# A change to a kernel

A Trainium2 kernel in raw Bass. Each change is traced through the code before it is run; then its result is given, and at the end why.

## The inputs

From the reference program:

~~~python
D_MODEL = 1024
BATCH = 1
SEQ = 256
DEPTH = 2
N_MIXERS = 3
BLOCK = 128
RMS_EPS = 1e-6
SWA_HEADS = 16
SWA_KV_HEADS = 2
SWA_HEAD_DIM = 64
SWA_WINDOW = 128
REL_BUCKETS = 32
REL_MAX_DIST = 128
SB_HEADS = 16
SB_HEAD_DIM = 64
MLA_HEADS = 16
MLA_NOPE_DIM = 64
MLA_ROPE_DIM = 32
MLA_V_DIM = 64
MLA_Q_RANK = 384
MLA_KV_RANK = 256
ROPE_THETA = 10000.0
FFN_DIM = 2816
N_EXPERTS = 8
TOP_K = 2
EXPERT_DIM = 3584
kernel_name = 'hybrid_swa_stickbreak_mla_moe_trunk'
_drawn_inputs = setup_inputs
def setup_inputs(seed: int = 0) -> dict:
    key = jax.random.key(seed)
    ks = jax.random.split(key, 24)
    f32 = jnp.float32
    nA, nB, nC = _n_layers_of(0), _n_layers_of(1), _n_layers_of(2)
    n_dense, n_moe = len(range(0, DEPTH, 2)), len(range(1, DEPTH, 2))
    def w(k, shape, fan_in):
        return jax.random.normal(k, shape, f32) * (fan_in ** -0.5)
    def gain(k, shape):
        return 1.0 + 0.02 * jax.random.normal(k, shape, f32)
    qkv_a = (SWA_HEADS + 2 * SWA_KV_HEADS) * SWA_HEAD_DIM
    mla_down = MLA_Q_RANK + MLA_KV_RANK + MLA_ROPE_DIM
    return {
        'x': jax.random.normal(ks[0], (BATCH, SEQ, D_MODEL), f32),
        'rel_bias': 0.5 * jax.random.normal(ks[1], (REL_BUCKETS, SWA_HEADS), f32),
        'attn_norm': gain(ks[2], (DEPTH, D_MODEL)),
        'ffn_norm': gain(ks[3], (DEPTH, D_MODEL)),
        'final_norm': gain(ks[4], (D_MODEL,)),
        'swa_w_qkv': w(ks[5], (nA, D_MODEL, qkv_a), D_MODEL),
        'swa_b_qkv': 0.02 * jax.random.normal(ks[6], (nA, qkv_a), f32),
        'swa_sinks': 0.5 * jax.random.normal(ks[7], (nA, SWA_HEADS), f32),
        'swa_w_o': w(ks[8], (nA, SWA_HEADS * SWA_HEAD_DIM, D_MODEL), SWA_HEADS * SWA_HEAD_DIM),
        'sb_w_qkv': w(ks[9], (nB, D_MODEL, 3 * SB_HEADS * SB_HEAD_DIM), D_MODEL),
        'sb_w_o': w(ks[10], (nB, SB_HEADS * SB_HEAD_DIM, D_MODEL), SB_HEADS * SB_HEAD_DIM),
        'mla_w_down': w(ks[11], (nC, D_MODEL, mla_down), D_MODEL),
        'mla_q_norm': gain(ks[12], (nC, MLA_Q_RANK)),
        'mla_w_uq': w(ks[13], (nC, MLA_Q_RANK, MLA_HEADS * (MLA_NOPE_DIM + MLA_ROPE_DIM)), MLA_Q_RANK),
        'mla_kv_norm': gain(ks[14], (nC, MLA_KV_RANK)),
        'mla_w_ukv': w(ks[15], (nC, MLA_KV_RANK, MLA_HEADS * (MLA_NOPE_DIM + MLA_V_DIM)), MLA_KV_RANK),
        'mla_w_o': w(ks[16], (nC, MLA_HEADS * MLA_V_DIM, D_MODEL), MLA_HEADS * MLA_V_DIM),
        'ffn_w_gate': w(ks[17], (n_dense, D_MODEL, FFN_DIM), D_MODEL),
        'ffn_w_up': w(ks[18], (n_dense, D_MODEL, FFN_DIM), D_MODEL),
        'ffn_w_down': w(ks[19], (n_dense, FFN_DIM, D_MODEL), FFN_DIM),
        'moe_router': w(ks[20], (n_moe, D_MODEL, N_EXPERTS), D_MODEL),
        'moe_w_gate': w(ks[21], (n_moe, N_EXPERTS, D_MODEL, EXPERT_DIM), D_MODEL),
        'moe_w_up': w(ks[22], (n_moe, N_EXPERTS, D_MODEL, EXPERT_DIM), D_MODEL),
        'moe_w_down': w(ks[23], (n_moe, N_EXPERTS, EXPERT_DIM, D_MODEL), EXPERT_DIM),
    }
def setup_inputs(seed=0):
    import zlib
    import numpy as np
    out = dict(_drawn_inputs(seed))
    spreads = {}
    factors = {'final_norm': 2.872, 'swa_sinks': 5.349}
    for name, (base, spread) in spreads.items():
        noise = np.random.default_rng([zlib.crc32(name.encode()), seed]).standard_normal(out[name].shape)
        drawn = base * np.exp(spread * noise) if base else spread * noise
        out[name] = __import__('jax').numpy.asarray(drawn.astype(out[name].dtype))
    for name, factor in factors.items():
        out[name] = (out[name] * factor).astype(out[name].dtype)
    return out
~~~

## The kernel

This version passes the check below. Parts that the changes do not touch are left out, as marked.

~~~python
from contextlib import ExitStack
import numpy as np
import concourse.bass as bass
from concourse import mybir
F32 = mybir.dt.float32
F32R = mybir.dt.float32r
I32 = mybir.dt.int32
ALU = mybir.AluOpType
ACT = mybir.ActivationFunctionType
AX = mybir.AxisListType
P = 128
SEQ, D = 256, 1024
TB = SEQ // P
DT = D // P
HALF = 512
DH = D // HALF
# ... lines 17 to 39 left out
HALF_T = DT // 2
RAW = 7
SPLIT = 3
# ... lines 43 to 81 left out
N_MOE = AT["moe"]
MOE_UNITS = len(ENDS) - N_MOE
assert MOE_UNITS % RAW == 0 and MOE_UNITS % SPLIT == 0
COUNTS = [(2 if n < N_MOE else 1) * (key is None) for n, key in enumerate(ENDS)]
COUNTED = np.cumsum(COUNTS).tolist()
MOE_COUNTED = COUNTED[-1] - COUNTED[N_MOE - 1]
# ... lines 88 to 132 left out
def plan():
# ... lines 134 to 142 left out
    u.use(("R", 0), 1)
# ... lines 144 to 175 left out
    u.use(("R", 1), 7)
# ... lines 177 to 186 left out
        for dh in range(DH):
# ... lines 188 to 194 left out
    u.use(("R", 2), 0)
# ... lines 196 to 206 left out
    for dh in range(DH):
# ... lines 208 to 210 left out
    u.use("logits", 5)
    u.use("places", 0)
# ... lines 213 to 224 left out
    for dh in range(DH):
# ... lines 226 to 237 left out
class Steps:
    def __init__(self, engine, sem):
        self.engine, self.sem, self.n, self.i, self.each = engine, sem, 0, None, 0
    def mark(self, instruction):
        instruction.then_inc(self.sem, 1)
        self.n += 1
    def settle(self):
        self.engine.wait_ge(self.sem, self.n if self.i is None else self.i * self.each + self.n)
# ... lines 246 to 249 left out
def build(nc, a):
    ctx = ExitStack()
    with ctx:
# ... lines 253 to 256 left out
        raw = [sb(f"raw{n}", [P, HALF_T, HALF]) for n in range(RAW)]
        high = [sb(f"high{n}", [P, HALF_T, HALF], F32R) for n in range(SPLIT)]
        low = [sb(f"low{n}", [P, HALF_T, HALF], F32R) for n in range(SPLIT)]
# ... lines 260 to 291 left out
        rstd = sb("rstd", [P, len(NORMS), TB])
# ... lines 293 to 314 left out
        before = consts[:, C_BEFORE:C_BEFORE + P]
# ... lines 316 to 368 left out
        raw_full = [sem(f"raw_full{n}") for n in range(RAW)]
        high_done = sem("high_done")
        low_done = sem("low_done")
# ... lines 372 to 402 left out
        root_ready = sem("root_ready")
        h_ready = sem("h_ready")
# ... lines 405 to 433 left out
        dve_steps = sem("dve_steps")
# ... lines 435 to 454 left out
        def used(eng, n, i=None):
# ... lines 456 to 458 left out
            elif n < N_MOE:
# ... lines 460 to 462 left out
        def through(n, i):
            return n + 1 if i is None else i * MOE_UNITS + (n + 1)
        narrow = {AT["kv0"] + n: 2 * KV * HD for n in range(2)}
        for kind in ("gate", "up"):
            for n in range(2):
                narrow[AT[("ffn", kind, FFN_BLOCKS - 1)] + n] = FFN - (FFN_BLOCKS - 1) * HALF
        def make_high(act, n, i=None):
            r = n % RAW
            value = 16 * (n // RAW + 1)
            act.wait_ge(raw_full[r], value if i is None else i * (16 * MOE_UNITS // RAW) + value)
            if n >= SPLIT:
                used(act, n - SPLIT, i)
            c = narrow.get(n, HALF)
            nc.scalar.copy(high[n % SPLIT][:, :, 0:c], raw[r][:, :, 0:c]).then_inc(high_done, 1)
        def make_high_halves(act, n):
            r, c = n % RAW, narrow.get(n, HALF)
            act.wait_ge(raw_full[r], 16)
            for part, signal in ((0, half_high), (1, high_done)):
                tiles = slice(part * HALF_T // 2, (part + 1) * HALF_T // 2)
                nc.scalar.copy(high[n % SPLIT][:, tiles, 0:c], raw[r][:, tiles, 0:c]).then_inc(signal, 1)
        def make_low_halves(dve, n, halves):
            r, c = n % RAW, narrow.get(n, HALF)
            for part, made, signal in ((0, half_high, half_low), (1, high_done, low_done)):
                dve.wait_ge(made, halves if part == 0 else n + 1)
                tiles = slice(part * HALF_T // 2, (part + 1) * HALF_T // 2)
                nc.vector.tensor_tensor(low[n % SPLIT][:, tiles, 0:c], raw[r][:, tiles, 0:c],
                                        high[n % SPLIT][:, tiles, 0:c].bitcast(F32), ALU.subtract).then_inc(signal, 1)
        def make_low(dve, n, i=None):
            dve.wait_ge(high_done, through(n, i))
            c = narrow.get(n, HALF)
            nc.vector.tensor_tensor(low[n % SPLIT][:, :, 0:c], raw[n % RAW][:, :, 0:c],
                                    high[n % SPLIT][:, :, 0:c].bitcast(F32), ALU.subtract).then_inc(low_done, 1)
        def make_low_half(dve, n, part):
            dve.wait_ge(high_done, through(n, None))
            tiles = slice(part * HALF_T // 2, (part + 1) * HALF_T // 2)
            ins = nc.vector.tensor_tensor(low[n % SPLIT][:, tiles, :], raw[n % RAW][:, tiles, :],
                                          high[n % SPLIT][:, tiles, :].bitcast(F32), ALU.subtract)
            if part == 1:
                ins.then_inc(low_done, 1)
        def hidden(b):
            if b < FFN_BLOCKS - 1:
                return hid_high[:, :], hid_low[:, :]
            return [t[:, HALF_T:HALF_T + HALF // SEQ, :].rearrange("p t s -> p (t s)") for t in (inT_high, inT_low)]
        def by_tiles(slot):
            return slot[:, :, :].rearrange("p t (c n) -> p (t c) n", c=2)
        def by_rows(slot):
            return slot[:, :, :].rearrange("p (t c) n -> p t (c n)", c=DH)
        def probabilities(engine, g):
            s = score[g % 3]
            for tb, c0, c1 in ((1, 0, 2 * P), (0, 2 * P, 3 * P)):
                inv = inverse[:, g % 3, tb, :].unsqueeze(2).to_broadcast([P, GROUP, c1 - c0])
                ins = engine.tensor_tensor(s[:, :, c0:c1], s[:, :, c0:c1], inv, ALU.mult)
            ins.then_inc(probs_ready[g], 1)
        def half_of(b):
            return slice(b % 2 * HALF, (b % 2 + 1) * HALF)
        block = ctx.enter_context(nc.Block())
        @block.sync
        def _(sp):
            for tb in range(TB):
                sp.dma_start(x[:, tb, :], a["x"][0, tb * P:(tb + 1) * P, :]).then_inc(x_loaded[tb], 16)
            def load(n, dst, src, i=None):
                if i is not None or n >= RAW:
                    sp.wait_ge(low_done, through(n - RAW, i))
                sp.dma_start(dst, src).then_inc(raw_full[n % RAW], 16)
            def row_half(n, w, k, c0, c1, i=None):
                r0 = k * HALF_T * P
                load(n, raw[n % RAW][:, :, 0:c1 - c0],
                     w[r0:r0 + HALF_T * P, c0:c1].rearrange("(t p) n -> p t n", p=P), i)
            def columns(n, w, c0, c1, i=None):
                for k in range(2):
                    row_half(n + k, w, k, c0, c1, i)
            def deep_half(n, w, lo):
                load(n, by_tiles(raw[n % RAW]), w[:, lo:lo + SEQ].rearrange("(t p) n -> p t n", p=P))
            def deep_columns(n, w, c0):
                for c in range(2):
                    deep_half(n + c, w, c0 + c * SEQ)
            def quarters(n, w, c0):
                for k in range(2):
                    for dh in range(DH):
                        m, r0, lo = n + DH * k + dh, k * HALF_T * P, c0 + dh * HALF
                        load(m, raw[m % RAW][:, :, :],
                             w[r0:r0 + HALF_T * P, lo:lo + HALF].rearrange("(t p) n -> p t n", p=P))
            def rows(n, w, r0, r1, i=None):
                for k in range((r1 - r0) // (2 * P)):
                    lo = r0 + 2 * k * P
                    load(n + k, by_rows(raw[(n + k) % RAW]), w[lo:lo + 2 * P, :].rearrange("(t p) n -> p t n", p=P), i)
# ... lines 549 to 588 left out
            for tb in range(TB):
                for dh in range(DH):
# ... lines 591 to 596 left out
                    cols = slice(dh * HALF, (dh + 1) * HALF)
# ... lines 598 to 600 left out
        def _(pool):
# ... lines 602 to 604 left out
            nc.gpsimd.affine_select(out=ident, in_=ones[:, :], compare_op=ALU.is_equal, fill=0.0, base=0, pattern=[[-1, P]],
# ... lines 606 to 617 left out
            for n in range(2):
                heads = slice(n * H // 2, (n + 1) * H // 2)
# ... lines 620 to 636 left out
            for tb in range(TB):
                pool.wait_ge(h_ready, (tb + 1) * DH)
                rows = slice(tb * P, (tb + 1) * P)
# ... lines 640 to 659 left out
        def _(act):
# ... lines 661 to 673 left out
            def split_to(n):
                while highs[0] <= n:
                    make_high(act, highs[0])
                    highs[0] += 1
            def squares(tb, dh):
                cols = slice(dh * HALF, (dh + 1) * HALF)
# ... lines 680 to 796 left out
            for kind, b in block_order(FFN_BLOCKS):
                if kind == "gate" and whole_depth(("ffn", kind, b)):
                    for c in range(2):
                        split_to(AT[("ffn", kind, b)] + c + SPLIT)
                        act.wait_ge(gate_scaled, 2 * (b - 1) + c + 1)
                        cols = slice(c * HALF, (c + 1) * HALF)
# ... lines 803 to 805 left out
                if kind == "gate":
                    for c in range(2 if b < FFN_BLOCKS - 1 else 1):
                        taken(act, ("fg", b, c))
                        cols = slice(c * HALF, (c + 1) * HALF)
# ... lines 810 to 820 left out
            def log_one_plus_exp(b):
                act.wait_ge(clamped_ready, b + 1)
                steps.mark(nc.scalar.activation(soft[b % 2], soft[b % 2], ACT.Exp))
                steps.settle()
# ... lines 825 to 855 left out
            split_to(N_MOE)
# ... lines 857 to 859 left out
            norm(3, added("wo1"), lambda: routed_part(1), lambda: split_to(N_MOE + 1))
            routed_part(3)
            nc.scalar.preload_act_table(ACT.Exp)
            split_to(N_MOE + 1)
            split_to(N_MOE + SPLIT - 1)
# ... lines 865 to 871 left out
            def item(i, last):
# ... lines 873 to 876 left out
                def split_to(n):
                    while done[0] <= (min(n, MOE_UNITS - 1) if last else n):
                        make_high(act, N_MOE + done[0], i)
                        done[0] += 1
                for kind, b in block_order(BLOCKS):
                    n = end(("moe", kind, b)) - N_MOE
# ... lines 883 to 926 left out
        def _(dve):
            V = nc.vector
            steps = Steps(dve, dve_steps)
            lows = [0]
            def split_to(n):
                while lows[0] <= n:
                    make_low(dve, lows[0])
                    lows[0] += 1
            def add_to_x(key, tb, dh, i=None, scale=None):
                b = full(dve, key, i)
                part = x[:, tb, dh * HALF:(dh + 1) * HALF]
                if scale is None:
                    ins = V.tensor_tensor(part, part, b, ALU.add)
                else:
                    ins = V.scalar_tensor_tensor(part, b, scale, part, ALU.mult, ALU.add)
                freed(ins, key)
                return ins
            def routed_part(j):
                b = full(dve, ("xT", j))
                freed(V.tensor_copy(routed[:, 2 * j:2 * j + 2, :].rearrange("p t s -> p (t s)"), b), ("xT", j))
            def norm(k, name=None, unit=None):
                def inverse_root(tb, sums):
                    dve.wait_ge(sumsq_ready, sums)
                    V.tensor_tensor(total_sq[:, tb:tb + 1], sumsq[:, tb, 0:1], sumsq[:, tb, 1:2],
                                    ALU.add).then_inc(total_sq_ready, 1)
                    dve.wait_ge(root_ready, TB * k + tb + 1)
                    steps.mark(V.reciprocal(rstd[:, k, tb:tb + 1], root[:, tb:tb + 1]))
                def scaled(tb, halves=range(DH)):
                    for dh in halves:
                        cols = slice(dh * HALF, (dh + 1) * HALF)
                        V.scalar_tensor_tensor(h[:, tb, cols], x[:, tb, cols], rstd[:, k, tb:tb + 1], gain_row[:, cols],
                                               ALU.mult, ALU.mult).then_inc(h_ready, 1)
                before = len(NORM_ORDER) * k
                for n, (tb, dh) in enumerate(NORM_ORDER):
                    if name is not None:
                        if unit is not None:
                            split_to(unit)
                        if n == len(NORM_ORDER) - 1:
                            inverse_root(0, before + n)
                        add_to_x((name, dh, tb), tb, dh)
                if name is None:
                    inverse_root(0, before + len(NORM_ORDER) - 1)
                dve.wait_ge(gain_loaded, 16 * (k - LATE + 1))
                steps.settle()
                if k == 3:
                    routed_part(0)
                    scaled(0, (0,))
# ... lines 974 to 980 stand in the diff
                scaled(1)
            inputs = [0]
            def input_part_low(name, j):
                inputs[0] += 1
                dve.wait_ge(input_high_ready, inputs[0])
                part = slice(2 * j, 2 * j + 2)
                b = bank[:, USES[(name, j)][0], :].rearrange("p (t s) -> p t s", t=2)
                freed(V.tensor_tensor(inT_low[:, part, :], b, inT_high[:, part, :].bitcast(F32), ALU.subtract), (name, j))
            def gained_part_low(name, j, gain):
                inputs[0] += 1
                dve.wait_ge(input_high_ready, inputs[0])
                b = bank[:, USES[(name, j)][0], :]
                for s in range(2):
                    t = 2 * j + s
                    ins = V.scalar_tensor_tensor(inT_low[:, t, :], b[:, s * SEQ:(s + 1) * SEQ], gain[:, t:t + 1],
                                                 inT_high[:, t, :].bitcast(F32), ALU.mult, ALU.subtract)
                freed(ins, (name, j))
            def row_scales(k, unit=None):
                dve.wait_ge(sumsq_ready, TB * DH * (k + 1))
                V.tensor_tensor(total_sq[:, :], sumsq[:, :, 0], sumsq[:, :, 1], ALU.add).then_inc(total_sq_ready, TB)
                if unit is not None:
                    split_to(unit)
                dve.wait_ge(root_ready, TB * (k + 1))
                steps.mark(V.reciprocal(rstd[:, k, :], root[:, :]))
                steps.settle()
                V.tensor_tensor(diagonal, ident.unsqueeze(1).to_broadcast([P, TB, P]),
                                rstd[:, k, :].unsqueeze(2).to_broadcast([P, TB, P]), ALU.mult).then_inc(diagonal_ready, 1)
            def spread_scales(k):
                b = full(dve, ("R", k))
                freed(V.tensor_copy(spread, b[:, 0:SEQ]), ("R", k))
                taken(dve, ("R", k))
            def by_token(v):
                return v.unsqueeze(1).to_broadcast([P, 2, SEQ])
            def late_norm(k, name, unit, early, scales=(None, None)):
                def add(dh, tb):
# ... lines 1016 to 1032 left out
            for t in range(2):
                steps.mark(V.tensor_scalar(inT_high[:, t, :], b[:, t * SEQ:(t + 1) * SEQ], gains[0][:, t:t + 1], None, ALU.mult))
            steps.settle()
            for t in range(2):
                ins = V.scalar_tensor_tensor(inT_low[:, t, :], b[:, t * SEQ:(t + 1) * SEQ], gains[0][:, t:t + 1],
                                             inT_high[:, t, :].bitcast(F32), ALU.mult, ALU.subtract)
            freed(ins, ("hT0", 0))
            make_low_halves(dve, AT["kv0"], 1)
            lows[0] = 1
# ... lines 1042 to 1046 left out
            lows[0] = AT["q0"] + 1
# ... lines 1048 to 1051 left out
            for tb in range(TB):
                cols = slice(tb * 2 * KV * HD, (tb + 1) * 2 * KV * HD)
# ... lines 1054 to 1070 left out
            def queries(j):
                b = full(dve, ("q", j))
                steps.mark(V.tensor_tensor(qT[:, 2 * j:2 * j + 2, :], b.rearrange("p (t s) -> p t s", t=2),
                                           by_token(spread), ALU.mult))
                steps.settle()
# ... lines 1076 to 1092 left out
            def shifts(g):
# ... lines 1094 to 1097 left out
                V.tensor_reduce(peak[:, m, 1, :], s[:, :, 0:2 * P], axis=AX.X, op=ALU.max)
                steps.mark(V.tensor_reduce(peak[:, m, 0, :], s[:, :, 2 * P:3 * P], axis=AX.X, op=ALU.max))
                steps.settle()
                ms = minus_sinks[:, GROUP * g:GROUP * (g + 1)].unsqueeze(1).to_broadcast([P, TB, GROUP])
                steps.mark(V.scalar_tensor_tensor(shift[:, m, :, :], peak[:, m, :, :], -1.0, ms, ALU.mult, ALU.min))
                steps.settle()
                V.tensor_tensor(sink_gap[:, m, :, :], shift[:, m, :, :], ms, ALU.subtract).then_inc(max_ready, 1)
            def inverses(g):
                m = g % 3
                dve.wait_ge(exp_done, g + 1)
                steps.mark(V.tensor_tensor(total[:, m, :, :], row_sum[:, m, :, :], sink_exp[:, m, :, :], ALU.add))
                steps.settle()
# ... lines 1110 to 1141 left out
            def ffn_low(b):
                cols = 2 * HALF if b < FFN_BLOCKS - 1 else HALF
                dve.wait_ge(f_high_ready, b + 1)
                V.tensor_tensor(hidden(b)[1], f_prod[:, 0:cols], hidden(b)[0].bitcast(F32),
                                ALU.subtract).then_inc(f_low_ready, 1)
            def halves_added(key, n, out, ahead=SPLIT):
                split_to(n + SPLIT - 1)
                for s in range(2):
                    p = full(dve, (*key, s))
                    ins = V.tensor_reduce(out[:, s * SEQ:(s + 1) * SEQ], p.rearrange("p (a s) -> p s a", a=2), axis=AX.X, op=ALU.add)
# ... lines 1152 to 1155 left out
            for kind, b in block_order(FFN_BLOCKS):
                if whole_depth(("ffn", kind, b)):
                    for c in range(2):
                        cols = slice(c * HALF, (c + 1) * HALF)
# ... lines 1160 to 1182 left out
                if kind == "up":
                    for c in range(2 if b < FFN_BLOCKS - 1 else 1):
# ... lines 1185 to 1188 left out
                        cols = slice(c * HALF, (c + 1) * HALF)
# ... lines 1190 to 1226 left out
            def fails_low(b):
                dve.wait_ge(fail_high_ready, b + 1)
                V.tensor_tensor(fail_low[b % 2], soft[b % 2], fail_high[b % 2].bitcast(F32),
                                ALU.subtract).then_inc(fail_low_ready, 1)
            def half_split(n, part):
                make_low_half(dve, n, part)
                lows[0] = n + part
            def values_out(vh, tb):
                b = full(dve, ("v1", vh, tb))
                freed(V.tensor_scalar(v_sb[:, tb, vh * HALF:(vh + 1) * HALF], b, rstd[:, 2, tb:tb + 1], None, ALU.mult),
                      ("v1", vh, tb))
            for j in range(2):
                halves_added(("k1", j), AT["k1"] + j, head_sums[j % 2])
                keys_scaled(j)
            halves_added(("k1", 2), AT["k1"] + 2, head_sums[0], SPLIT - 1)
            clamp(0)
            split_to(AT["v1"] + 1)
            keys_scaled(2)
            soft_plus(0)
            fails_low(0)
            clamp(1)
            halves_added(("k1", 3), AT["k1"] + 3, head_sums[1], SPLIT - 1)
            keys_scaled(3)
            soft_plus(1)
            fails_low(1)
            ahead = [(AT["v1"] + 2, 0), (AT["v1"] + 2, 1), (AT["v1"] + 3, 0), (AT["v1"] + 3, 1), (AT["wo1"], 0), (AT["wo1"], 1)]
            for b in range(2, FT):
                clamp(b)
                half_split(*ahead[b - 2])
                soft_plus(b)
                if b >= 6:
                    values_out(0, b - 6)
                fails_low(b)
            values_out(1, 0)
            values_out(1, 1)
            input_part_low("oT1", 0)
            split_to(AT["wo1"] + 1)
            for j in range(1, FT // 2):
# ... lines 1265 to 1271 stand in the diff
            def wide(v):
                return v.unsqueeze(2).to_broadcast([P, TB, E])
            R = [route[:, n, :, :] for n in range(12)]
            K = [picks[:, n, :] for n in range(12)]
            logits = R[0]
            steps.settle()
            b = full(dve, "logits")
            freed(V.tensor_tensor(logits, b[:, 0:TB * E].rearrange("p (t e) -> p t e", t=TB), wide(rstd[:, 3, :]), ALU.mult),
                  "logits")
            taken(dve, "logits")
            for tb in range(TB):
                mine = logits[:, tb, :].unsqueeze(2).to_broadcast([P, E, E])
                others = logits[:, tb, :].unsqueeze(1).to_broadcast([P, E, E])
                steps.mark(V.tensor_tensor(better[:, tb, :, E:2 * E], others, mine, ALU.is_equal))
            for tb in range(TB):
                mine = logits[:, tb, :].unsqueeze(2).to_broadcast([P, E, E])
                others = logits[:, tb, :].unsqueeze(1).to_broadcast([P, E, E])
                steps.mark(V.tensor_tensor(better[:, tb, :, 0:E], others, mine, ALU.is_gt))
            steps.settle()
            for tb in range(TB):
                steps.mark(V.tensor_tensor(better[:, tb, :, E:2 * E], better[:, tb, :, E:2 * E], tie, ALU.mult))
            steps.settle()
# ... lines 1294 to 1303 stand in the diff
            link(V.tensor_scalar(posm[:, :, :], R[9], -1.0, None, ALU.add))
            def choose(e):
                steps.mark(V.tensor_copy(pcol[:, :, :], posm[:, :, e]))
                steps.settle()
                for tb in range(TB):
                    ins = V.tensor_scalar(place[:, tb, :], iota, pcol[:, tb, :], None, ALU.is_equal)
                ins.then_inc(place_ready, 1)
            def choose_weights(e):
                V.tensor_copy(token[:, :, 1:2], comb[:, :, e]).then_inc(weights_ready, 1)
            def gathered_part(name, q, value):
                dve.wait_ge(gathered_high_ready, value)
                part = slice(4 * q, 4 * q + 4)
                b = bank[:, USES[(name, q)][0], :].rearrange("p (t s) -> p t s", t=4)
                V.tensor_tensor(gathered_low[:, part, :], b, gathered_high[:, part, :].bitcast(F32),
                                ALU.subtract).then_inc(gathered_ready[q], 1)
            def item(i, last):
                def hidden_low(b):
                    dve.wait_ge(input_high_ready, i * BLOCKS + (inputs[0] + b + 1))
                    freed(V.tensor_tensor(hid_low[:, half_of(b)], bank[:, USES[("hidT", b)][0], :],
                                          hid_high[:, half_of(b)].bitcast(F32), ALU.subtract), ("hidT", b))
                done = [SPLIT]
                def split_to(n):
                    while done[0] <= (min(n, MOE_UNITS - 1) if last else n):
                        make_low(dve, N_MOE + done[0], i)
                        done[0] += 1
                for kind, b in block_order(BLOCKS):
                    n = end(("moe", kind, b)) - N_MOE
                    last_hidden = kind == "down" and b == BLOCKS - 2
                    split_to(n + SPLIT - 1 - last_hidden)
                    if kind == "gate" and b >= 1:
                        hidden_low(b - 1)
                    elif kind == "up":
                        p = full(dve, ("u", b), i)
                        taken(dve, ("g", b), i)
                        freed(V.tensor_tensor(e_prod[b % 2], e_silu[b % 2], p[0:CAP, :], ALU.mult), ("u", b))
                        if b == 0:
                            split_to(n + SPLIT)
                            dve.wait_ge(summed, i * 16 + SUM_STARTS)
                            steps.mark(V.tensor_copy(slot_sum[:, :], next_slots[:, :]))
                            steps.settle()
                            steps.mark(V.scalar_tensor_tensor(slot_spare[:, :], slot_sum[:, 2:3], minus_slot_id,
                                                              slot_sum[:, 0:1], ALU.mult, ALU.add))
                            steps.settle()
                            steps.mark(V.tensor_scalar(slot_spare[:, :], slot_spare[:, :], slot_id, None, ALU.add))
                            steps.settle()
                            V.tensor_copy(slot_row[:, :], slot_spare[:, :]).then_inc(slots_ready, 1)
                            if not last:
                                here = posm[:, :, bass.ds(i & (E - 1), 1)]
                                steps.mark(V.tensor_scalar(here, here, -float(CAP), None, ALU.add))
                                choose(bass.ds((i + 1) & (E - 1), 1))
                                choose_weights(bass.ds((i + 1) & (E - 1), 1))
                        elif b == 1:
                            p = full(dve, "next", i)
                            if not last:
                                steps.mark(V.tensor_copy(next_slots[:, :], p[:, 0:3]))
                                freed(V.tensor_copy(next_token[:, :], p[:, 0:1]), "next")
                            else:
                                freed(V.tensor_copy(place_back, p[0:CAP, 0:SEQ]), "next")
                    elif last_hidden:
                        hidden_low(BLOCKS - 1)
                        if not last:
                            gathered_part("gather", 0, i * 2 + 3)
                        split_to(n + SPLIT - 1)
                        if not last:
                            gathered_part("gather", 1, i * 2 + 4)
                if last:
                    dve.wait_ge(x_back, 16 * TB)
                    for n in range(TB * DH):
                        add_to_x(("scatter", n), n % TB, n // TB, i)
                else:
# ... lines 1374 to 1380 stand in the diff
            ins = V.tensor_reduce(crowd[:, 0:1], b[:, TB * E:(TB + 1) * E], axis=AX.X, op=ALU.max)
            freed(ins, "places")
            taken(dve, "places")
            for n in range(1, PASSES):
                V.tensor_scalar(crowd[:, n:n + 1], crowd[:, 0:1], float(n * CAP), float(E), ALU.is_gt, ALU.mult)
            link(V.memset(crowd[:, PASSES:PASSES + 1], float(E)))
            link(V.tensor_reduce(crowd[:, PASSES + 1:PASSES + 2], crowd[:, 1:PASSES + 1], axis=AX.X, op=ALU.add))
            V.tensor_copy(n_items[:, :], crowd[:, PASSES + 1:PASSES + 2]).then_inc(items_ready, 1)
            dve.wait_ge(gap_exp, 1)
            link(V.tensor_scalar(K[6], K[5], 1.0, None, ALU.add))
            link(V.reciprocal(K[7], K[6]))
            link(V.tensor_tensor(K[8], K[5], K[7], ALU.mult))
            link(V.tensor_tensor(R[7], R[1], wide(K[7]), ALU.mult))
            link(V.tensor_tensor(R[8], R[4], wide(K[8]), ALU.mult))
            link(V.tensor_tensor(comb[:, :, :], R[7], R[8], ALU.add))
# ... lines 1396 to 1401 stand in the diff
            steps.settle()
            freed(V.tensor_copy(next_token[:, :], b[:, 0:1]), "first slots")
            dve.wait_ge(items_ready, 1)
            items = dve.value_load(n_items[0:1, 0:1], min_val=E, max_val=PASSES * E)
            with dve.Fori(0, items - 1) as i:
                steps.loop(i, 6)
                item(i, False)
                steps.end()
            item(items - 1, True)
            k = len(NORMS) - 1
            dve.wait_ge(gain_loaded, 16 * (k - LATE + 1))
            taken(dve, ("scatter", TB * DH - 1), items - 1)
            V.tensor_tensor(x_gained[1], x[:, 1, HALF:D], gain_row[:, HALF:D], ALU.mult).then_inc(half_gained[1], 1)
            dve.wait_ge(sumsq_ready, len(NORM_ORDER) * (k + 1))
            V.tensor_tensor(total_sq[:, :], sumsq[:, :, 0], sumsq[:, :, 1], ALU.add).then_inc(total_sq_ready, TB)
            dve.wait_ge(root_ready, TB * (k + 1))
            V.reciprocal(rstd[:, k, :], root[:, :]).then_inc(rstd_ready, 1)
            dve.wait_ge(rstd_ready, 1)
            for tb in range(TB):
                V.scalar_tensor_tensor(h[:, tb, 0:HALF], x[:, tb, 0:HALF], rstd[:, k, tb:tb + 1], gain_row[:, 0:HALF],
                                       ALU.mult, ALU.mult).then_inc(h_ready, 1)
        @block.tensor
        def _(pe):
            def mm(out, lhsT, rhs, start, stop, **kw):
                return nc.tensor.matmul(out, lhsT, rhs, start=start, stop=stop, **kw)
            def unit(n, i=None):
                pe.wait_ge(low_done, through(n, i))
                return high[n % SPLIT], low[n % SPLIT]
            def used_up(ins, n):
                if ENDS[n] is None:
                    ins.then_inc(units_used, COUNTS[n])
            def product(out, left, right, start, stop, **kw):
                mm(out, left[0], right[0], start, False, **kw)
                mm(out, left[0], right[1], False, False, **kw)
                return mm(out, left[1], right[0], False, stop, **kw)
            arriving = []
# ... lines 1438 to 1458 left out
            def turned_half(name, dh, added):
                for tb in range(TB):
                    taken(pe, (added, dh, tb))
                    for t in range(dh * HALF_T, (dh + 1) * HALF_T):
                        turned(name, tb, t)
            def keep_clock(key, n):
                b = begin(pe, key)
                for _ in range(n):
                    mm(b, ones[:, :], ones[:, :].unsqueeze(1).to_broadcast([P, 4, P]), True, True)
            def arrive(name):
                arriving.extend((name, j) for j in range(4))
            def scales_spread(k):
                pe.wait_ge(diagonal_ready, k + 1)
                b = begin(pe, ("R", k))
                filled(mm(b[:, 0:SEQ], ones[:, :], diagonal, True, True), ("R", k))
            def from_heads(k):
                arriving.extend((f"oT{k}", j) for j in range(4))
            every = slice(0, SEQ)
            def tokens(tb):
                return slice(tb * P, (tb + 1) * P)
            def by_tokens(name, n0, between=(None,) * 4, middle=None):
                for k in range(2):
                    for dh in range(DH):
                        n = n0 + DH * k + dh
                        w = unit(n)
                        for tb in range(TB):
                            key = (name, dh, tb)
                            b = begin(pe, key) if k == 0 else bank[:, USES[key][0], :]
                            for t in range(HALF_T):
                                ins = product(b, inputs(HALF_T * k + t, tokens(tb)), (w[0][:, t, :], w[1][:, t, :]),
                                              k == 0 and t == 0, k == 1 and t == HALF_T - 1)
# ... lines 1490 to 1496 left out
            def by_features(keys, n0, between=None, middle=None):
                for k in range(2):
                    w = unit(n0 + k)
                    for j, key in enumerate(keys):
                        b = begin(pe, key) if k == 0 else bank[:, USES[key][0], :]
                        for s in range(2):
                            for t in range(HALF_T):
                                cols = slice((2 * j + s) * P, (2 * j + s + 1) * P)
                                ins = product(b[:, s * SEQ:(s + 1) * SEQ], (w[0][:, t, cols], w[1][:, t, cols]),
                                              inputs(HALF_T * k + t, every), k == 0 and s == 0 and t == 0,
                                              k == 1 and t == HALF_T - 1, skip_group_check=True)
# ... lines 1508 to 1514 left out
            def by_features_deep(keys, n0, middle=None, between=None):
                for c in range(2):
                    w = unit(n0 + c)
                    wh, wl = by_tiles(w[0]), by_tiles(w[1])
                    for s in range(2):
# ... lines 1520 to 1522 left out
                        for t in range(DT):
                            inputs(t, every)
                            cols = slice(s * P, (s + 1) * P)
# ... lines 1526 to 1541 left out
            keep_clock(("R", 0), 2)
# ... lines 1543 to 1551 left out
            for k in range(2):
                if k == 0:
                    pe.wait_ge(half_low, 1)
                    w = high[AT["kv0"] % SPLIT], low[AT["kv0"] % SPLIT]
# ... lines 1556 to 1559 left out
                for tb in range(TB):
                    for t in range(HALF_T):
                        if (k, tb, t) == (0, 0, HALF_T // 2):
                            unit(AT["kv0"])
                        ins = product(b[:, tb * n:(tb + 1) * n], inputs(HALF_T * k + t, tokens(tb)),
                                      (w[0][:, t, 0:n], w[1][:, t, 0:n]), k == 0 and tb == 0 and t == 0,
                                      k == 1 and t == HALF_T - 1, skip_group_check=True)
# ... lines 1567 to 1585 left out
            def queries_of(g, middle):
                n = AT["q0"] + g
                if g == 0:
                    pe.wait_ge(half_low, 2)
                    w = high[n % SPLIT], low[n % SPLIT]
# ... lines 1591 to 1594 left out
                for s in range(2):
                    cols = slice(s * P, (s + 1) * P)
                    for t in range(DT):
                        if (g, s, t) == (0, 0, HALF_T):
# ... lines 1599 to 1604 left out
            def swa_scores(g):
# ... lines 1606 to 1609 left out
                for kind, tb, n in (("s1", 1, 2 * P), ("s0", 0, P)):
                    b = [begin(pe, (kind, g, half)) for half in range(2)]
                    for j in range(2):
                        for half in range(2):
                            heads = slice(half * HD, (half + 1) * HD)
# ... lines 1615 to 1649 left out
            def output(dh, k, blocks, tiles):
                n = AT["wo0"] + DH * k + dh
                w = unit(n)
                for tb in blocks:
                    key = ("wo0", dh, tb)
                    b = begin(pe, key) if k == 0 and 0 in tiles else bank[:, USES[key][0], :]
                    for t in tiles:
                        ins = product(b, inputs(HALF_T * k + t, tokens(tb)), (w[0][:, t, :], w[1][:, t, :]),
                                      k == 0 and t == 0, k == 1 and t == HALF_T - 1)
                    if k == 1 and HALF_T - 1 in tiles:
                        filled(ins, key)
                return ins
            early, late = range(HALF_T // 2), range(HALF_T // 2, HALF_T)
# ... lines 1663 to 1676 left out
            output(1, 1, (1,), range(HALF_T))
            arrive("hT1")
            def ffn_down(b):
                n0 = AT[("ffn", "down", b)]
                pe.wait_ge(f_low_ready, b + 1)
                for k in range(end(("ffn", "down", b)) - n0 + 1):
# ... lines 1683 to 1688 left out
                    for tb, s, dh in steps:
# ... lines 1690 to 1694 left out
                        cols = slice(dh * HALF, (dh + 1) * HALF)
# ... lines 1696 to 1716 left out
            def sb_scores(n):
# ... lines 1718 to 1721 left out
                for kb in range(TB):
                    for half in range(2):
                        heads = slice(half * HD, (half + 1) * HD)
# ... lines 1725 to 1774 left out
            def values_part(n, tiles):
# ... lines 1776 to 1778 left out
                b = begin(pe, key) if k == 0 and 0 in tiles else bank[:, USES[key][0], :]
                for t in tiles:
                    ins = product(b, inputs(HALF_T * k + t, tokens(tb)), (w[0][:, t, :], w[1][:, t, :]),
                                  k == 0 and t == 0, k == 1 and t == HALF_T - 1)
                if HALF_T - 1 in tiles:
                    if k == 1:
                        filled(ins, key)
                    if tb == 1:
                        used_up(ins, AT["v1"] + n // 2)
            sb_scores(1)
            values_part(0, range(HALF_T))
            for n in range(FT - 2):
                sb_sums(n)
                values_part(n + 1, early)
                sb_scores(n + 2)
                values_part(n + 1, late)
            sb_sums(FT - 2)
            values_part(FT - 1, range(HALF_T))
            sb_values(0)
            sb_values(1)
            sb_sums(FT - 1)
            for n in range(2, FT):
                sb_values(n)
            from_heads(1)
            by_tokens("wo1", AT["wo1"])
            for dh in range(DH):
                for tb in range(TB):
                    taken(pe, ("wo1", dh, tb))
                    for t in range(dh * HALF_T, (dh + 1) * HALF_T):
                        key = ("xT", t // 2)
                        b = begin(pe, key) if tb == 0 and t % 2 == 0 else bank[:, USES[key][0], :]
                        c = t % 2 * SEQ + tb * P
                        ins = nc.tensor.transpose(b[:, c:c + P], x[:, tb, t * P:(t + 1) * P], ident)
                        if tb == TB - 1 and t % 2 == 1:
                            filled(ins, key)
            keep_clock("places", 1)
            pe.wait_ge(router_ready, 1)
            b = begin(pe, "logits")
            for t in range(DT):
                if t % 2 == 0:
                    taken(pe, ("xT", t // 2))
                for tb in range(TB):
# ... lines 1821 to 1827 stand in the diff
            mm(b[:, 0:2 * E], before, chosen, True, False, skip_group_check=True)
            mm(b[:, E:3 * E], ones[:, :], chosen, False, False, skip_group_check=True)
            filled(mm(b[:, 2 * E:3 * E], ones[:, :], chosen[:, 0:E], False, True, skip_group_check=True), "places")
            def first_gather():
                for q in range(2):
                    b = begin(pe, ("first gather", q))
                    for n in range(4):
                        for tb in range(TB):
                            t = 4 * q + n
                            ins = mm(b[:, n * CAP:(n + 1) * CAP], h[:, tb, t * P:(t + 1) * P], place[:, tb, :],
                                     tb == 0, tb == TB - 1)
                    filled(ins, ("first gather", q))
            def transposed_rows(i):
                pe.wait_ge(rows_gathered, i * 16 + 16)
                for q in range(2):
                    b = begin(pe, ("gather", q), i)
                    for n in range(4):
                        t = 4 * q + n
                        ins = nc.tensor.transpose(b[:, n * CAP:(n + 1) * CAP], h_rows[:, t * P:(t + 1) * P], ident)
                    filled(ins, ("gather", q))
            def slot_sums(key, i=None):
                b = begin(pe, key, i)
                for tb in range(TB):
                    ins = mm(b[0:CAP, 0:3], place[:, tb, :], token[:, tb, :], tb == 0, tb == TB - 1)
                filled(ins, key)
            def gate_or_up(kind, b, i):
                n0, key = AT[("moe", kind, b)], (kind[0], b)
                out = begin(pe, key, i)
                for k in range(2):
                    w = unit(n0 + k, i)
                    if kind == "gate" and b == 0:
                        pe.wait_ge(gathered_ready[k], i + 1)
                    for t in range(HALF_T):
                        tt = HALF_T * k + t
                        ins = product(out[0:CAP, :], (gathered_high[:, tt, :], gathered_low[:, tt, :]),
                                      (w[0][:, t, :], w[1][:, t, :]), tt == 0, tt == DT - 1)
# ... lines 1864 to 1873 left out
            def expert_down(b, i):
# ... lines 1875 to 1877 left out
                for k in range(2):
# ... lines 1879 to 1883 left out
                    for s, dh in steps:
# ... lines 1885 to 1889 left out
                        cols = slice(dh * HALF, (dh + 1) * HALF)
# ... lines 1891 to 1927 left out
            keep_clock(("first gather", 1), 1)
# ... lines 1929 to 1952 left out
~~~

## The check

Each version is built for the chip and then run in the instruction-level simulator with its race detector on. The run must end, and the outputs must be finite and agree with the reference within bounds. A version can fail by a data race, a semaphore race, a deadlock, NaN or inf, wrong values, a read of memory that it has not written, or a refusal by the build. The simulator fills memory that was never written with NaN and refuses most reads of bytes that still belong to an earlier tile.

## Change 1, to the kernel above

~~~diff
--- before.py
+++ after.py
@@ -974,7 +974,7 @@
                     inverse_root(1, before + len(NORM_ORDER))
                     routed_part(2)
                     scaled(0, (1,))
-                    return lambda: scaled(1)
+                    return lambda dh: scaled(1, (dh,))
                 scaled(0)
                 inverse_root(1, before + len(NORM_ORDER))
                 steps.settle()
@@ -1265,7 +1265,9 @@
                 input_part_low("oT1", j)
             split_to(end("v1") + SPLIT)
             last_scaled = norm(3, "wo1", N_MOE)
-            split_to(N_MOE + 1)
+            steps.settle()
+            last_scaled(0)
+            make_low_half(dve, N_MOE + 1, 0)
             def link(ins):
                 steps.mark(ins)
                 steps.settle()
@@ -1294,10 +1296,7 @@
             rank = R[2]
             link(V.tensor_reduce(rank, better, axis=AX.X, op=ALU.add))
             V.tensor_scalar(R[6], rank, 2.0, None, ALU.is_lt).then_inc(picks_ready, 1)
-            steps.mark(V.tensor_reduce(K[0], logits, axis=AX.X, op=ALU.max))
-            steps.mark(V.tensor_scalar(R[4], rank, 1.0, None, ALU.is_equal))
-            steps.mark(V.tensor_scalar(R[1], rank, 0.0, None, ALU.is_equal))
-            last_scaled()
+            last_scaled(1)
             b = full(dve, "places")
             link(V.scalar_tensor_tensor(R[9], b[:, 0:TB * E].rearrange("p (t e) -> p t e", t=TB), 1.0, R[6],
                                         ALU.add, ALU.mult))
@@ -1374,7 +1373,9 @@
                     split_to(MOE_UNITS + SPLIT - 1)
             V.tensor_copy(token[:, :, :].rearrange("p t c -> p (t c)"), consts[:, C_TOKEN:C_TOKEN + 3 * TB])
             choose(slice(0, 1))
-            steps.settle()
+            steps.mark(V.tensor_reduce(K[0], logits, axis=AX.X, op=ALU.max))
+            steps.mark(V.tensor_scalar(R[1], rank, 0.0, None, ALU.is_equal))
+            link(V.tensor_scalar(R[4], rank, 1.0, None, ALU.is_equal))
             link(V.tensor_tensor(R[3], R[4], logits, ALU.mult))
             link(V.tensor_reduce(K[2], R[3], axis=AX.X, op=ALU.add))
             V.tensor_tensor(K[4], K[2], K[0], ALU.subtract).then_inc(gap_ready, 1)
@@ -1396,6 +1397,8 @@
             choose_weights(slice(0, 1))
             for q in range(2):
                 gathered_part("first gather", q, q + 1)
+            make_low_half(dve, N_MOE + 1, 1)
+            lows[0] = N_MOE + 2
             split_to(N_MOE + SPLIT - 1)
             b = full(dve, "first slots")
             steps.mark(V.tensor_copy(next_slots[:, :], b[:, 0:3]))
@@ -1821,7 +1824,7 @@
                     ins = mm(b[:, tb * E:(tb + 1) * E], routed[:, t, tokens(tb)], router[:, t, :], t == 0 and tb == 0,
                              t == DT - 1, skip_group_check=True)
             filled(ins, "logits")
-            keep_clock("places", 3)
+            keep_clock("places", 1)
             pe.wait_ge(picks_ready, 1)
             chosen = route[:, 6, :, :].rearrange("p t e -> p (t e)")
             b = begin(pe, "places")
~~~

### Trace

1. Hunks in order.
 - Hunk 1: `norm(3)` now returns `lambda dh: scaled(1, (dh,))`; touches `h[:, 1, half]` and `h_ready`.
 - Hunk 2: after `norm(3, "wo1", N_MOE)`, the full low split of unit N_MOE+1 is replaced by `steps.settle()`, `last_scaled(0)` and the first half of that split. Touches `rstd`, `h`, `low`, `raw`, `high`, `high_done`.
 - Hunk 3: K[0], R[4], R[1] leave the spot after `picks_ready`; `last_scaled()` becomes `last_scaled(1)`.
 - Hunk 4: K[0], R[1], R[4] are computed after `choose(slice(0, 1))`, and the bare settle there goes.
 - Hunk 5: the second half of unit N_MOE+1's low split, then `lows[0] = N_MOE + 2`, after the first gathered parts.
 - Hunk 6: `keep_clock("places", 3)` becomes 1; PSUM bank 0.

2. Hunk 1, `h_ready` counts. Old order of increments: scaled(0,(0,)), scaled(0,(1,)), then scaled(1) for dh 0 and 1. New order: (0,0), (0,1), (1,0), (1,1). GpSimd waits `(tb + 1) * DH`, so 2 for block 0 and 4 for block 1. The fourth increment is still the last half of block 1, and VectorE is a strict FIFO. The count still names the right bytes.

3. Hunk 2, is `rstd[:, 3, 1]` visible to `last_scaled(0)`? `inverse_root(1, ...)` marks its reciprocal on `dve_steps`. The Trainium skill's VectorE page says the drain does not make a same-engine read-after-write safe, so a wait is required. The added `steps.settle()` waits for every mark so far, that reciprocal included. The later `last_scaled(1)` is covered by the same wait.

4. Is `x[:, 1, 0:HALF]` visible there? The adds in `add_to_x` go through `freed(ins, key)`, not through `steps.mark`. `inverse_root(1, before + len(NORM_ORDER))` waits `sumsq_ready` for all four squares. ScalarE computes these from x; its call is `norm(3, added("wo1"), ...)`, and a sum of squares of a half needs that half's add. The DVE wait for all four therefore follows all four adds. `gain_row` is covered by `dve.wait_ge(gain_loaded, ...)` inside `norm`.

5. Can the earlier write of `h[:, 1, 0:512]` hit a reader of older contents? GpSimd's `h_ready` waits start from zero at this norm, and the next writes to h printed are those of the last norm. Block 0 of the same buffer is written even earlier by `scaled(0, (0,))`. The allocation of h is left out, so sharing of its bytes cannot be read; no printed line shows a reader.

6. Unit N_MOE+1, first half. `norm(3, "wo1", N_MOE)` runs `split_to(N_MOE)`, leaving `lows[0] = N_MOE + 1` and N_MOE+1 low_done increments issued. `make_low_half(dve, N_MOE + 1, 0)` waits `high_done` for N_MOE+2, the same value the removed `make_low` awaited at this place. ScalarE supplies it in `split_to(N_MOE + 1)` within or just after its norm(3), so nothing new is awaited. Tiles 0:2 of `low[(N_MOE+1) % 3]` are written with no increment. The slot's older reader is unit N_MOE-2; `make_high` waited `used(act, n - SPLIT, i)` before its copy, and the DVE follows that copy.

7. Second half. Tiles 2:4 are written and `low_done` goes to N_MOE+2. Does any DVE split fall between the halves and confuse the count? From the first half to hunk 5 the printed code has linked arithmetic, `choose`, `choose_weights` and `gathered_part`, and no call to the outer `split_to`. The `split_to` calls in `item` are inside a function called later, with `done = [SPLIT]`. Then `lows[0] = N_MOE + 2` and `split_to(N_MOE + 2)` makes exactly unit N_MOE+2, giving N_MOE+3. Item 0 begins at unit N_MOE+3. No unit is made twice or skipped. The narrow table holds kv0 and the last FFN block only, so full-width halves suit this unit.

8. Do raw and high survive until the second half? raw[(N_MOE+1) % 7] is next loaded for N_MOE+8, and `load` waits `through(n - RAW, i)`, which is N_MOE+2 in item 0: reached only by the second half. high[(N_MOE+1) % 3] is next written for N_MOE+4, after `used` of N_MOE+1, and TensorE uses that unit only after `unit` sees N_MOE+2. Both holds move with the increment. A read of the first half by TensorE follows the second half's increment on the in-order VectorE.

9. Could the later increment close a wait cycle? Before it, the DVE waits for "logits", for "places", for `gap_exp`, and for `gathered_high_ready` 1 and 2.
 - TensorE reaches "places" and the first gather before `gate_or_up`, where `unit(n0 + 1)` of gate 0 needs N_MOE+2; that call also waits `gathered_ready[k]`, which the same gathered parts raise before the second half. The call order in the left-out tail of TensorE cannot be read in full.
 - ScalarE's pre-loop splits end at N_MOE+2, whose slot needs N_MOE-1 used, a wo1 unit.
 - SP blocks at N_MOE+8 at the earliest. Its lines there are left out, but the DVE needs no later expert unit before hunk 5.
 
 "first slots" is still awaited after the split. No printed wait points back.

10. Hunk 3, R[6] to R[9]. R[6] has no step mark and the removed instructions stood between it and R[9]. Is the read still ordered? R[9] follows `full(dve, "places")`, TensorE fills that bank from `chosen` after `pe.wait_ge(picks_ready, 1)`, so the wait implies R[6] has landed. `last_scaled(1)` stands between and touches neither.

11. Do rank and logits survive to hunk 4? rank is R[2] and logits R[0]. The printed writes in between go to R[6], R[9], posm, token, pcol and place. R[3] is written only afterwards. Both sources were settled long before, by `link` on rank and by settles after logits. K[0], R[1] and R[4] have no reader in between.

12. Order inside hunk 4. K[0] and R[1] are marked, and `link` on R[4] marks and waits for all three. Then R[3] reads R[4] and logits, K[2] is linked, and K[4] reads K[2] and K[0]. R[7] and R[8] read R[1] and R[4] later still. The removed settle guarded the old marks; the link replaces it. `choose` settles pcol itself before place reads it. `link`, `rank` and `logits` are all defined earlier in the same function. `b` remains the "places" bank for the crowd reduction, since `choose` assigns no outer b.

13. Place and h for the first gather. Its lhsT is h for both blocks and its rhs is place. `last_scaled(1)` still precedes `choose` on the DVE, and `place_ready` follows on the same queue, so h keeps its place before the gather.

14. Hunk 6. `keep_clock` writes the bank with start and stop both true, and its values are discarded. The real group opens with `mm(b[:, 0:2 * E], ..., True, False)`, whose first flag clears the bank's written bits over its quadrants by the PSUM page. One filler instead of three changes no count, since `keep_clock` calls no `filled`.

15. Weighing. The riskiest access is the early read by `last_scaled(0)`, closed by the added `steps.settle()` for rstd and by the `sumsq_ready` wait for x. The split unit is closed by the single low_done increment on its second half and by `lows[0] = N_MOE + 2`. No fault follows from the printed lines; what remains is unseen sharing of h and the unseen tail on TensorE. The forecast is a pass.

Verdict before the run: it passes the check (chance of passing: 92 in 100).

### Result

The version passed the check. It also gave the right result on a Trainium2 chip.

## Why change 1 passed

A near version failed with a data race:

~~~text
RaceCondition: Single-core race (core 0)
READ(rstd) without proper synchronization with prior op WRITE(rstd) which is DVE instruction #315, but this READ is only synchronized with DVE instructions through #314.
Prior Instruction I-2621 : DVE Reciprocal wait:S[root_ready]>=8 out=[dt.float32@rstd_set+7:[[10, 128], [1, 1]]] in=[dt.float32@root_set+1:[[2, 128], [1, 1]]]  update:S[dve_steps]++1
[cut]
~~~

From that version to this one:

~~~diff
--- before.py
+++ after.py
@@ -494,11 +494,4 @@
                                     high[n % SPLIT][:, :, 0:c].bitcast(F32), ALU.subtract).then_inc(low_done, 1)
         def make_low_half(dve, n, part):
-            dve.wait_ge(high_done, through(n, None))
-            tiles = slice(part * HALF_T // 2, (part + 1) * HALF_T // 2)
-            ins = nc.vector.tensor_tensor(low[n % SPLIT][:, tiles, :], raw[n % RAW][:, tiles, :],
-                                          high[n % SPLIT][:, tiles, :].bitcast(F32), ALU.subtract)
-            if part == 1:
-                ins.then_inc(low_done, 1)
-        def make_low_part(dve, n, part):
             dve.wait_ge(high_done, through(n, None))
             tiles = slice(part * HALF_T // 2, (part + 1) * HALF_T // 2)
@@ -1273,6 +1266,7 @@
             split_to(end("v1") + SPLIT)
             last_scaled = norm(3, "wo1", N_MOE)
+            steps.settle()
             last_scaled(0)
-            make_low_part(dve, N_MOE + 1, 0)
+            make_low_half(dve, N_MOE + 1, 0)
             def link(ins):
                 steps.mark(ins)
@@ -1404,5 +1398,5 @@
             for q in range(2):
                 gathered_part("first gather", q, q + 1)
-            make_low_part(dve, N_MOE + 1, 1)
+            make_low_half(dve, N_MOE + 1, 1)
             lows[0] = N_MOE + 2
             split_to(N_MOE + SPLIT - 1)
~~~

The easiest place to break is the new early call `last_scaled(0)`. It runs `scaled(1, (0,))`, which reads `rstd[:, k, tb:tb + 1]` for k = 3, tb = 1. The value comes from `steps.mark(V.reciprocal(...))` at the end of `inverse_root(1, before + len(NORM_ORDER))`.

The settle inside `norm` stands before that reciprocal, so it cannot cover it. In the old kernel the call stood far later, after a `link` call and other settles. Moved up, only the added `steps.settle()` waits for that mark.

The near version lacks this line. Its message names `READ(rstd)` against "DVE instruction #315", synchronized only "through #314". The writer waits `S[root_ready]>=8`, which is TB * 3 + 1 + 1 = 8, and bumps `dve_steps`: the tb = 1 reciprocal of norm 3. The reader is not printed; likely it is `last_scaled(0)`.

The rule is in the message, and the Trainium skill's VectorE page agrees: the drain does not make a same-engine read-after-write safe.

The split unit holds because `low_done` rises only when `part == 1`, and `lows[0] = N_MOE + 2` precedes the next `split_to`. The chip run gave the right result.

The trace in hindsight. The forecast was right. Step 3 decided it: it named the tb = 1 reciprocal, the missing drain guarantee and the added settle. Two slips did no harm. Step 12 says that the removed settle guarded the old marks, but `link` on R[9] and the settle inside `choose` had already waited for them, and no mark followed, so that settle was redundant. Step 11's list of writes leaves out `h`, which `last_scaled(1)` writes. Step 4 rested partly on ScalarE's squares, whose waits are left out; step 5 on the unseen allocation of h; step 9 on TensorE's unseen call order and SP's unseen lines. The passing run found no race or deadlock there in the simulator, and the chip gave the right result.

To carry over. When a VectorE read is moved up nearer to the VectorE write it depends on, check that a semaphore wait covering that very write, or an explicit drain, still lies between them; queue order and the automatic DRAIN after every DVE op do not suffice.
